# Start phase of the hybrid step kernel: order and priority of normalisation, transposes and the first query projections

A Trainium2 kernel in Tile, reviewed for correctness before it was run.

## The reference

~~~python
import jax, jax.numpy as jnp
from jax import lax
import numpy as np
D_MODEL = 2048
BATCH = 1
SEQ = 512
DEPTH = 1
DEC_BATCH = 8
DEC_SEQ = 4
PAST_LEN = 512
PAGE_SIZE = 128
N_META = 16
D_ATTN = D_MODEL // 2
HEAD_DIM = 128
N_HEADS = D_ATTN // HEAD_DIM
D_CONV = D_MODEL // 2
CONV_WIDTH = 3
Q_BLOCK = 128
RMS_EPS = 1e-6
SB_BIAS_INIT = -7.0
SPLIT_SIZES = (D_ATTN, D_ATTN, D_ATTN, D_ATTN, D_CONV, D_CONV, D_CONV, D_CONV, D_MODEL, D_MODEL)
IN_COLS = sum(SPLIT_SIZES)
kernel_name = "stickbreak_shortconv_parallel_hybrid_step"
def rmsnorm(x, g):
    xf = x.astype(jnp.float32)
    y = xf * lax.rsqrt(jnp.mean(xf * xf, axis=-1, keepdims=True) + RMS_EPS)
    return (y * g.astype(jnp.float32)).astype(x.dtype)
def split_offsets():
    return [int(v) for v in np.cumsum(SPLIT_SIZES)[:-1]]
def stick_breaking(q, k, v, q_pos, k_pos, b_sb):
    z = (jnp.einsum('bqhd,bkhd->bhqk', q, k).astype(jnp.float32) * (HEAD_DIM ** -0.5)
         + b_sb.astype(jnp.float32)[None, :, None, None])
    mask = k_pos[None, :] < q_pos[:, None]
    log_keep = jnp.where(mask, jax.nn.log_sigmoid(-z), 0.0)
    after = lax.cumsum(log_keep, axis=3, reverse=True) - log_keep
    attn = jnp.where(mask, jnp.exp(jax.nn.log_sigmoid(z) + after), 0.0)
    return jnp.einsum('bhqk,bkhd->bqhd', attn.astype(v.dtype), v)
def attend_prompt(q, k, v, b_sb):
    b, t = q.shape[0], q.shape[1]
    nqb = -(-t // Q_BLOCK)
    pad = nqb * Q_BLOCK - t
    qp = jnp.pad(q, ((0, 0), (0, pad), (0, 0), (0, 0)))
    qb = qp.reshape(b, nqb, Q_BLOCK, N_HEADS, HEAD_DIM).transpose(1, 0, 2, 3, 4)
    q_pos = jnp.arange(nqb * Q_BLOCK).reshape(nqb, Q_BLOCK)
    k_pos = jnp.arange(t)
    out = lax.map(lambda a: stick_breaking(a[0], k, v, a[1], k_pos, b_sb), (qb, q_pos))
    return out.transpose(1, 0, 2, 3, 4).reshape(b, nqb * Q_BLOCK, N_HEADS, HEAD_DIM)[:, :t]
def causal_conv(u_ext, w, b):
    length = u_ext.shape[1] - (CONV_WIDTH - 1)
    y = b
    for i in range(CONV_WIDTH):
        y = y + w[i] * u_ext[:, i:i + length]
    return y
def mixer_layer(x, conv_hist, attend, g_pre, w_in, b_sb, b_gate, w_conv, b_conv, w_pa, w_pc, w_out, g_post):
    bsz, t = x.shape[0], x.shape[1]
    h = rmsnorm(x, g_pre)
    q, k, v, ga, cb, cc, ch, gc, ma, mc = jnp.split(h @ w_in, split_offsets(), axis=-1)
    q = q.reshape(bsz, t, N_HEADS, HEAD_DIM)
    k = k.reshape(bsz, t, N_HEADS, HEAD_DIM)
    v = v.reshape(bsz, t, N_HEADS, HEAD_DIM)
    a = attend(q, k, v, b_sb).reshape(bsz, t, D_ATTN) * jax.nn.silu(ga)
    u = cc * ch
    u_ext = jnp.concatenate([conv_hist.astype(u.dtype), u], axis=1)
    c = cb * causal_conv(u_ext, w_conv, b_conv) * jax.nn.silu(gc)
    merged = (jax.nn.sigmoid(ma + b_gate[:D_MODEL]) * (a @ w_pa)
              + jax.nn.sigmoid(mc + b_gate[D_MODEL:]) * (c @ w_pc))
    y = x + rmsnorm(merged @ w_out, g_post)
    return y, k, v, u_ext[:, -(CONV_WIDTH - 1):]
def setup_inputs(seed: int = 0) -> dict:
    key = jax.random.key(seed)
    ks = jax.random.split(key, 20)
    n_pages = PAST_LEN // PAGE_SIZE
    n_used = DEC_BATCH * n_pages
    n_pool = n_used + (n_used + 3) // 4
    perm = jax.random.permutation(ks[0], n_pool)
    page_table = perm[:n_used].reshape(DEC_BATCH, n_pages).astype(jnp.int32)
    nrm = lambda k, s, sc: jax.random.normal(k, s, jnp.float32) * sc
    return {
        "x_prompt": nrm(ks[1], (BATCH, SEQ, D_MODEL), 1.0),
        "x_sample": nrm(ks[2], (DEC_BATCH, DEC_SEQ, D_MODEL), 1.0),
        "cache_k": nrm(ks[3], (DEPTH, n_pool, PAGE_SIZE, N_HEADS, HEAD_DIM), 1.0),
        "cache_v": nrm(ks[4], (DEPTH, n_pool, PAGE_SIZE, N_HEADS, HEAD_DIM), 1.0),
        "state_conv": nrm(ks[5], (DEPTH, DEC_BATCH, CONV_WIDTH - 1, D_CONV), 1.0),
        "page_table": page_table,
        "meta_tokens": nrm(ks[6], (N_META, D_MODEL), 1.0),
        "g_pre": 1.0 + nrm(ks[7], (DEPTH, D_MODEL), 0.02),
        "w_in": nrm(ks[8], (DEPTH, D_MODEL, IN_COLS), D_MODEL ** -0.5),
        "b_sb": SB_BIAS_INIT + nrm(ks[16], (DEPTH, N_HEADS), 0.1),
        "b_gate": nrm(ks[9], (DEPTH, 2 * D_MODEL), 0.02),
        "w_conv": nrm(ks[10], (DEPTH, CONV_WIDTH, D_CONV), CONV_WIDTH ** -0.5),
        "b_conv": nrm(ks[11], (DEPTH, D_CONV), 0.02),
        "w_pa": nrm(ks[12], (DEPTH, D_ATTN, D_MODEL), D_ATTN ** -0.5),
        "w_pc": nrm(ks[13], (DEPTH, D_CONV, D_MODEL), D_CONV ** -0.5),
        "w_out": nrm(ks[14], (DEPTH, D_MODEL, D_MODEL), D_MODEL ** -0.5),
        "g_post": 1.0 + nrm(ks[15], (DEPTH, D_MODEL), 0.02),
    }
def reference(x_prompt, x_sample, cache_k, cache_v, state_conv, page_table, meta_tokens,
              g_pre, w_in, b_sb, b_gate, w_conv, b_conv, w_pa, w_pc, w_out, g_post):
    bsz = x_prompt.shape[0]
    dec_b = x_sample.shape[0]
    meta = jnp.broadcast_to(meta_tokens[None].astype(x_prompt.dtype), (bsz, N_META, D_MODEL))
    xp = jnp.concatenate([meta, x_prompt], axis=1)
    xs = x_sample
    kp_l, vp_l, cp_l, ks_l, vs_l, cs_l = [], [], [], [], [], []
    for l in range(DEPTH):
        lw = (g_pre[l], w_in[l], b_sb[l], b_gate[l], w_conv[l], b_conv[l], w_pa[l], w_pc[l], w_out[l], g_post[l])
        zero_hist = jnp.zeros((bsz, CONV_WIDTH - 1, D_CONV), xp.dtype)
        xp, kp, vp, cp = mixer_layer(xp, zero_hist, attend_prompt, *lw)
        k_past = cache_k[l][page_table].reshape(dec_b, -1, N_HEADS, HEAD_DIM)
        v_past = cache_v[l][page_table].reshape(dec_b, -1, N_HEADS, HEAD_DIM)
        def attend_sample(q, k, v, bias, k_past=k_past, v_past=v_past):
            kf = jnp.concatenate([k_past.astype(k.dtype), k], axis=1)
            vf = jnp.concatenate([v_past.astype(v.dtype), v], axis=1)
            q_pos = k_past.shape[1] + jnp.arange(q.shape[1])
            k_pos = jnp.arange(kf.shape[1])
            return stick_breaking(q, kf, vf, q_pos, k_pos, bias)
        xs, ks_, vs_, cs_ = mixer_layer(xs, state_conv[l], attend_sample, *lw)
        kp_l.append(kp); vp_l.append(vp); cp_l.append(cp)
        ks_l.append(ks_); vs_l.append(vs_); cs_l.append(cs_)
    y_prompt = xp[:, N_META:]
    y_sample = xs
    return (y_prompt, y_sample, jnp.stack(kp_l), jnp.stack(vp_l), jnp.stack(cp_l),
            jnp.stack(ks_l), jnp.stack(vs_l), jnp.stack(cs_l))
_drawn_inputs = setup_inputs
def setup_inputs(seed=0):
    import zlib
    import numpy as np
    out = dict(_drawn_inputs(seed))
    spreads = {}
    factors = {'b_sb': 8.0, 'b_gate': 8.0, 'b_conv': 3.676, 'g_post': 3.875}
    for name, (base, spread) in spreads.items():
        noise = np.random.default_rng([zlib.crc32(name.encode()), seed]).standard_normal(out[name].shape)
        drawn = base * np.exp(spread * noise) if base else spread * noise
        out[name] = __import__('jax').numpy.asarray(drawn.astype(out[name].dtype))
    for name, factor in factors.items():
        out[name] = (out[name] * factor).astype(out[name].dtype)
    return out
~~~

## The kernel before

This version read memory that it had not written, or went out of bounds:

~~~text
RuntimeError: Attempt to read data for sbuf tensor h_hi_87 (id: 12) accessed memory that's partially uninitialized
~~~

Parts that the change does not touch are left out, as marked.

~~~python
from contextlib import ExitStack
import concourse.bass as bass
import concourse.tile as tile
from concourse import mybir
from concourse.masks import make_identity
from concourse._compat import with_exitstack
F32 = mybir.dt.float32
F32R = mybir.dt.float32r
I32 = mybir.dt.int32
AF = mybir.ActivationFunctionType
ALU = mybir.AluOpType
PSUM = bass.MemoryType.PSUM
DRAM = bass.MemoryType.DRAM
P = 128
D = 2048
KD = D // P
NMETA = 16
SEQ = 512
TP = NMETA + SEQ
DB, DT = 8, 4
TS = DB * DT
T = TP + TS
HC = 280
HM = NMETA // 2
ALL = ((0, HC), (HC, T))
QRY = ((HM, HC), (HC + HM, T))
TQ = T - NMETA
HQ = TQ // 2
HU = HQ + 2
PQ = SEQ
XT = ((((128, "p", 0),), ((0, 128, HM),)),
# ... lines 32 to 35 left out
H = 8
DA = 1024
NPG = 4
NPOOL = 40
EPS = 1e-6
DEC1 = 6
SCRATCH = 4096
FIRST = (2, 3, 4, 0, 1)
WARM = (8, 8)
NOW = 4
LNEXP = "natural_log_exp_and_others"
SCALE = P ** -0.5
GATE_Q, GATE_K, GATE_V, GATE_GA = 0, 1024, 2048, 3072
COL_CB, COL_CC, COL_CH, COL_GC, COL_MA, COL_MC = 4096, 5120, 6144, 7168, 8192, 10240
@with_exitstack
def hybrid_step_kernel(
    ctx: ExitStack,
    tc: tile.TileContext,
    x_prompt, x_sample, cache_k, cache_v, state_conv, page_table, meta_tokens,
    g_pre, w_in, b_sb, b_gate, w_conv, b_conv, w_pa, w_pc, w_out, g_post,
    y_prompt, y_sample, k_prompt, v_prompt, conv_prompt, k_sample, v_sample, conv_sample,
):
    nc = tc.nc
    pe, act, dve, pool = nc.tensor, nc.scalar, nc.vector, nc.gpsimd
    xp = x_prompt[0]
    xs = x_sample.rearrange("b t d -> (b t) d")
    yp = y_prompt[0]
    ys = y_sample.rearrange("b t d -> (b t) d")
    win = w_in[0]
    wout = w_out[0]
    kc = cache_k[0].rearrange("n s h d -> n s (h d)")
    vc = cache_v[0].rearrange("n s h d -> n s (h d)")
    const = ctx.enter_context(tc.tile_pool(name="const", bufs=1))
    dram = ctx.enter_context(tc.tile_pool(name="dram", bufs=1, space=DRAM))
    wraw = ctx.enter_context(tc.tile_pool(name="wraw", bufs=5))
    whl = ctx.enter_context(tc.tile_pool(name="whl", bufs=3))
    tok = ctx.enter_context(tc.tile_pool(name="tok", bufs=1))
    ps = ctx.enter_context(tc.tile_pool(name="ps", bufs=1, space=PSUM))
    def mm_ps():
        return ps.tile([P, 512], F32, tag="mm", name="mm", bufs=3)
    def z_ps():
        return ps.tile([P, 512], F32, tag="z", name="z", bufs=3)
    def o_ps():
        return ps.tile([P, 512], F32, tag="o", name="o", bufs=1)
    def t_ps():
        return ps.tile([P, 512], F32, tag="t", name="tp", bufs=1)
    qt_scr = dram.tile([H, P, TQ], F32, name="qt_scr")
    ident = const.tile([P, P], F32, name="ident")
    make_identity(nc, ident)
    eps_c = const.tile([P, 1], F32, name="eps_c")
    dve.memset(eps_c, EPS)
    zero_c = const.tile([P, 1], F32, name="zero_c")
    dve.memset(zero_c, 0.0)
    one_c = const.tile([P, 1], F32, name="one_c")
    dve.memset(one_c, 1.0)
    neg_one = const.tile([P, P], F32R, name="neg_one")
    dve.memset(neg_one.bitcast(F32), -1.0)
    neg_u = const.tile([P, P], F32R, name="neg_u")
    h_hi = tok.tile([P, KD, T], F32R, tag="A", name="h_hi")
    h_lo = tok.tile([P, KD, T], F32R, tag="B", name="h_lo")
    def load_x(xt, i):
        r = 0
        for n, src, r0 in XT[i][0]:
            nc.sync.dma_start(xt[r:r + n, :], {"p": xp, "m": meta_tokens, "s": xs}[src][r0:r0 + n, :])
            r += n
    def rstd_of(eng, out, ss, tmp, n, w=1, later=False):
        v, r, t = (tmp[:n, i * w:(i + 1) * w] for i in range(3))
        eng.tensor_scalar(out=v, in0=ss, scalar1=1.0 / D, scalar2=EPS, op0=ALU.mult, op1=ALU.add)
        act.activation(r, ss, AF.Ln, bias=eps_c[:n], scale=1.0 / D)
        act.activation(r, r, AF.Exp, scale=-0.5)
        def newton(pin=lambda ins: ins):
            pin(eng.tensor_mul(t, r, r))
            pin(eng.tensor_mul(t, t, v))
            pin(eng.tensor_scalar(out=t, in0=t, scalar1=-0.5, scalar2=1.5, op0=ALU.mult, op1=ALU.add))
            pin(eng.tensor_mul(out, r, t))
        if not later:
            newton()
        return newton
    stx = ExitStack()
    sp = stx.enter_context(tc.tile_pool(name="start", bufs=2))
    g_bc = sp.tile([P, D], F32, name="g_bc", bufs=1)
    tri = sp.tile([P, P], F32, name="tri", bufs=1)
    dve.memset(tri, -1.0)
    pool.affine_select(out=tri, in_=tri, pattern=[[-1, P]], compare_op=ALU.is_ge,
                       fill=0.0, base=0, channel_multiplier=1)
    dve.tensor_copy(neg_u, tri)
    act.preload_act_table_set(LNEXP)
    g_row = sp.tile([1, D], F32, name="g_row", bufs=1)
    act.dma_start(g_row, g_pre)
    one_row = sp.tile([1, P], F32, name="one_row", bufs=1)
    dve.memset(one_row, 1.0)
    def warm_up(n):
        pt = t_ps()
        for _ in range(n):
            tc.keep_in_program_order(pe.matmul(pt, lhsT=neg_one, rhs=neg_one.unsqueeze(1).broadcast_to([P, 4, P]),
                                               start=True, stop=True))
    warm_up(WARM[0])
    g_ps = []
    for c, mk in enumerate((mm_ps, mm_ps, mm_ps, z_ps)):
        pt = mk()
        tc.keep_in_program_order(pe.matmul(pt, lhsT=one_row, rhs=g_row[:, c * 512:(c + 1) * 512],
                                           start=True, stop=True))
        g_ps.append(pt)
    def g_copy(c):
        pin(dve.tensor_copy(g_bc[:, c * 512:(c + 1) * 512], g_ps[c]))
    start_ps = [z_ps, z_ps, o_ps, t_ps]
    warm_up(WARM[1])
    pin = tc.keep_in_program_order
    def norm_stats(i):
        n = sum(r[0] for r in XT[i][0])
        xt = sp.tile([P, D], F32, name="xt", bufs=3)[:n]
        load_x(xt, i)
        ss = sp.tile([P, 1], F32, name="ss", bufs=5)[:n]
        sq = sp.tile([P, D], F32, name="sq", bufs=1)[:n]
        rs = sp.tile([P, 1], F32, name="rs", bufs=5)[:n]
        tmp = sp.tile([P, 4], F32, name="rtmp", bufs=5)
        with tc.high_priority():
            act.activation(sq, xt, AF.Square, accum_out=ss)
            newton = rstd_of(dve, rs, ss, tmp, n, later=True)
        return (i, n, xt, rs), newton
    def norm_half(c, x):
        i, n, xt, rs = x
        hn = sp.tile([P, D // 2], F32, name="hn", bufs=4)[:n]
        cs = slice(c * 1024, (c + 1) * 1024)
        pin(dve.scalar_tensor_tensor(out=hn, in0=xt[:, cs], scalar=rs, in1=g_bc[:n, cs],
                                     op0=ALU.mult, op1=ALU.mult))
        low = []
        for kq in range(2):
            pt = start_ps[2 * c + kq]()
            pv = pt[:, :4 * n].rearrange("p (k t) -> p k t", t=n)
            for k in range(4):
                pe.transpose(out=pv[:, k, :], in_=hn[:, (4 * kq + k) * P:(4 * kq + k + 1) * P],
                             identity=ident[:n, :n])
            k0 = 8 * c + 4 * kq
            for r0, r1, t0 in XT[i][1]:
                dst = (slice(None), slice(k0, k0 + 4), slice(t0, t0 + r1 - r0))
                act.copy(h_hi[dst], pv[:, :, r0:r1])
                low.append((h_lo[dst], pv[:, :, r0:r1], h_hi.bitcast(F32)[dst]))
        def lows():
            for x in low:
                pin(dve.tensor_sub(*x))
        return lows
    def weights(srcs, pools=None, later=None):
        units = []
        for s, pl in zip(srcs, pools or [whl] * len(srcs)):
            raw = wraw.tile([P, 8, P], F32, tag="raw", name="raw")
            nc.sync.dma_start(raw, s.rearrange("(k p) c -> p k c", p=P))
            hi = pl.tile([P, 8, P], F32R, tag="hi", name="whi")
            lo = pl.tile([P, 8, P], F32R, tag="lo", name="wlo")
            act.copy(hi, raw)
            if later is None:
                dve.tensor_sub(lo, raw, hi.bitcast(F32))
            else:
                later.append((lo, raw, hi.bitcast(F32)))
            units.append((hi, lo))
        return units
    def gemm_into(outs, units, rhs, ranges):
        nk = 8 * len(units)
        for o, (t0, t1) in zip(outs, ranges):
            for k in range(nk):
                hi, lo = units[k // 8]
                whi, wlo = hi[:, k % 8, :], lo[:, k % 8, :]
                rh, rl = rhs(k)
                for n, (w, r) in enumerate(((whi, rh), (whi, rl), (wlo, rh))):
                    pe.matmul(o, lhsT=w, rhs=r[:, t0:t1],
                              start=(k == 0 and n == 0), stop=(k == nk - 1 and n == 2))
    def gemm(units, rhs, ranges):
        outs = [mm_ps()[:, :t1 - t0] for t0, t1 in ranges]
        gemm_into(outs, units, rhs, ranges)
        return outs
    def win_srcs(c):
        return [win[0:1024, c:c + P], win[1024:2048, c:c + P]]
    def h_rhs(k):
        return h_hi[:, k, :], h_lo[:, k, :]
    def proj(c, ranges):
        return gemm(weights(win_srcs(c)), h_rhs, ranges)
    def qparts(outs):
        return [(o, slice(i * HQ, (i + 1) * HQ)) for i, o in enumerate(outs)]
    def nparts(outs):
        a, b = outs
        return [(a[:, HM:HC], slice(NMETA, NMETA + HQ)), (b[:, HM:HC], slice(NMETA + HQ, T)),
                (a[:, 0:HM], slice(0, HM)), (b[:, 0:HM], slice(HM, NMETA))]
    START = ((HM, HM + 256), (HM + 256, T))
    q_o = {}
    w_low = []
    def low(n=1):
        for _ in range(n):
            pin(dve.tensor_sub(*w_low.pop(0)))
    def q_load(h, pools=None):
        return weights(win_srcs(GATE_Q + h * P), pools, w_low)
    def q_first(h, ws):
        o = mm_ps()[:, :256]
        gemm_into([o], ws, h_rhs, (START[0],))
        qf = sp.tile([P, 256], F32, name="qf", bufs=2)
        act.activation(qf, o, AF.Copy, scale=SCALE)
        pool.dma_start(qt_scr[h][:, 0:256], qf)
    x0, newton0 = norm_stats(0)
    x1, newton1 = norm_stats(1)
    wa = q_load(FIRST[0])
    g_copy(0), g_copy(1)
    newton0(pin)
    l00 = norm_half(0, x0)
    g_copy(2), g_copy(3)
    l01 = norm_half(1, x0)
    newton1(pin)
    l10 = norm_half(0, x1)
    l00()
    low()
    l10()
    x4, newton4 = norm_stats(4)
    wb = q_load(FIRST[1])
    q_first(FIRST[0], wa)
    l11 = norm_half(1, x1)
    l01()
    low()
    l11()
    x2, newton2 = norm_stats(2)
    low()
    newton4(pin)
    l40 = norm_half(0, x4)
    l41 = norm_half(1, x4)
    q_first(FIRST[1], wb)
    l40(), l41()
    wc = q_load(FIRST[2])
    x3, newton3 = norm_stats(3)
    low()
    newton2(pin)
    l20 = norm_half(0, x2)
    low()
    l21 = norm_half(1, x2)
    q_first(FIRST[2], wc)
    l20()
    low()
    l21()
    kept = [q_load(FIRST[3])]
    newton3(pin)
    l30 = norm_half(0, x3)
    low()
    l31 = norm_half(1, x3)
    q_first(FIRST[3], kept[0])
    low()
    l30(), l31()
    kept.append(q_load(FIRST[4], (whl, sp)))
    low(2)
    q_first(FIRST[4], kept[1])
    for h, ws in zip(FIRST[-2:], kept):
        q_o[h] = mm_ps()[:, :START[1][1] - START[1][0]]
        gemm_into([q_o[h]], ws, h_rhs, (START[1],))
    stx.close()
    bsb = const.tile([P, H], F32, name="bsb")
    bg = const.tile([P, 32], F32, name="bg")
    wcv = const.tile([P, 4, 8], F32, name="wcv")
    stc = const.tile([P, 8, 16], F32, name="stc")
    pt_i = const.tile([1, DB * NPG], I32, name="pt_i")
    pool.dma_start(bsb, b_sb.broadcast_to([P, H]))
    pool.dma_start(pt_i, page_table.rearrange("b p -> (b p)").unsqueeze(0))
    with tc.tile_pool(name="tbl", bufs=1) as tp:
        bg_n = tp.tile([32, P], F32, name="bg_n")
        pool.dma_start(bg_n, b_gate.rearrange("o (j p) -> (o j) p", p=P))
        wc_n = tp.tile([32, P], F32, name="wc_n")
        pool.dma_start(wc_n[0:24, :], w_conv.rearrange("o i (j p) -> (o i j) p", p=P))
        pool.dma_start(wc_n[24:32, :], b_conv.rearrange("o (j p) -> (o j) p", p=P))
        st_n = tp.tile([16, DA], F32, name="st_n")
        pool.dma_start(st_n, state_conv.rearrange("o b r c -> (o b r) c"))
        pt = t_ps()
        pe.transpose(out=pt[:, 0:32], in_=bg_n, identity=ident[:32, :32])
        pe.transpose(out=pt[:, 32:64], in_=wc_n, identity=ident[:32, :32])
        for i in range(8):
            pe.transpose(out=pt[:, 64 + 16 * i:80 + 16 * i], in_=st_n[:, i * P:(i + 1) * P],
                         identity=ident[:16, :16])
        act.copy(bg, pt[:, 0:32])
        act.copy(wcv.rearrange("p a b -> p (a b)"), pt[:, 32:64])
        act.copy(stc.rearrange("p a b -> p (a b)"), pt[:, 64:192])
    sg_scr = dram.tile([H, P, TQ], F32, name="sg_scr")
    a_scr = dram.tile([NOW, P, PQ], F32, name="a_scr")
    k_scr = dram.tile([H, P, T], F32, name="k_scr")
    vn_scr = dram.tile([H, TP, P], F32, name="vn_scr")
    v_scr = dram.tile([TS, DA], F32, name="v_scr")
    c_scr = dram.tile([8, P, TQ], F32, name="c_scr")
    gate_scr = dram.tile([KD, P, 2, TQ], F32, name="gate_scr")
    q_scr = dram.tile([TS, DA], F32, name="q_scr")
    z_new = const.tile([TS, DB, H, DT], F32, name="z_new")
    sg_s = const.tile([P, H, TS], F32, name="sg_s")
    def softplus_parts(e, l, r, t, src, bias, neg_bias=None):
        act.activation(e, src, AF.Abs, bias=bias)
        act.activation(e, e, AF.Exp, scale=-1.0)
        act.activation(l, e, AF.Ln, bias=one_c[:e.shape[0]])
        act.activation(r, src, AF.Relu, bias=bias)
        dve.tensor_scalar(out=t, in0=e, scalar1=1.0, scalar2=-1.0, op0=ALU.add, op1=ALU.add)
        dve.tensor_sub(t, e, t)
        dve.tensor_add(r, r, l)
        dve.tensor_add(r, r, t)
    dctx, d3ctx, hctx, nctx = (ExitStack() for _ in range(4))
    dp = dctx.enter_context(tc.tile_pool(name="dec", bufs=1, side="right"))
    z_all = dp.tile([P, NPG, DB, H, DT], F32, name="z_all")
    hp = hctx.enter_context(tc.tile_pool(name="heads", bufs=2, side="right"))
    qs_all = hp.tile([P, H, TS], F32, name="qs_all", bufs=1)
    def split_evac(hi, lo, raw_hi, raw_lo, scale=None):
        if scale is None:
            act.copy(hi, raw_hi)
            dve.tensor_sub(lo, raw_lo, hi.bitcast(F32))
        else:
            act.activation(hi, raw_hi, AF.Copy, scale=scale)
            dve.scalar_tensor_tensor(out=lo, in0=raw_lo, scalar=scale, in1=hi.bitcast(F32),
                                     op0=ALU.mult, op1=ALU.subtract)
    def natural(raw, nat, nat_s):
        pt = t_ps()
        for st in range(4):
            pe.transpose(out=pt[:, st * P:(st + 1) * P], in_=raw[:, st * P:(st + 1) * P], identity=ident)
        act.copy(nat[:, 0:4, :].rearrange("p a b -> p (a b)"), pt)
        pt = t_ps()
        pe.transpose(out=pt[0:16, 0:P], in_=raw[:, 512:TP], identity=ident)
        pe.transpose(out=pt[0:TS, P:2 * P], in_=raw[:, TP:T], identity=ident)
        dve.tensor_copy(nat[0:16, 4, :], pt[0:16, 0:P])
        dve.tensor_copy(nat_s, pt[0:TS, P:2 * P])
    BLK = {}
    for st, g, c0 in ((1, "B", 0), (4, "B", 400), (2, "C", 0), (3, "C", 272), (0, "A", 0)):
        ts = max(NMETA, st * P)
        BLK[st] = (g, c0, TP - ts, ts, min(P, TP - st * P))
    GW = {"A": 512, "B": 416, "C": 416}
    GROUPS = ("B", "C", "A")
    def tiles_of(g):
        return [(st, *BLK[st][1:]) for st in BLK if BLK[st][0] == g]
    def q_proj(h):
        qr = hp.tile([P, TQ], F32, name="qr", bufs=2)
        q0 = 0
        if h in FIRST:
            o = q_o[h] if h in q_o else proj(GATE_Q + h * P, START[1:])[0]
            q0, n = 256, HQ - 256
            blocks = ((o[:, 0:n], slice(q0, HQ)), (o[:, n + HM:], slice(HQ, TQ)))
        else:
            blocks = qparts(proj(GATE_Q + h * P, QRY))
# ... lines 368 to 371 left out
        pt = t_ps()
        pe.transpose(out=pt[0:TS, 0:P], in_=qr[:, PQ:TQ], identity=ident)
        qn = hp.tile([TS, P], F32, name="qn", bufs=1)
        act.copy(qn, pt[0:TS, 0:P])
        pool.dma_start(q_scr[:, h * P:(h + 1) * P], qn)
    def outputs(dst, dst_s, h, nat, nat_s):
        pool.dma_start(dst[0, 0, 0:512, h, :].rearrange("(a p) d -> p a d", p=P), nat[:, 0:4, :])
        pool.dma_start(dst[0, 0, 512:TP, h, :], nat[0:16, 4, :])
        pool.dma_start(dst_s[0, :, :, h, :].rearrange("b t d -> (b t) d"), nat_s)
    def k_split(pl, kr):
        khi = pl.tile([P, T], F32R, name="khi")
        klo = pl.tile([P, T], F32R, name="klo")
        split_evac(khi, klo, kr, kr)
        return khi, klo
    def v_split(pl, vn):
        vhi = pl.tile([P, 5, P], F32R, name="vhi", bufs=1)
        vlo = pl.tile([P, 5, P], F32R, name="vlo", bufs=1)
# ... lines 389 to 391 left out
    def k_proj(h):
        o = proj(GATE_K + h * P, ALL)
        kr = hp.tile([P, T], F32, name="raw", bufs=2)
        for ob, s in nparts(o):
            act.copy(kr[:, s], ob)
        kn = hp.tile([P, 5, P], F32, name="nat", bufs=1)
        ks = hp.tile([TS, P], F32, name="ks", bufs=1)
        natural(kr, kn, ks)
        outputs(k_prompt, k_sample, h, kn, ks)
        zz = z_ps()[0:TS, 0:TS]
        pe.matmul(zz, lhsT=kr[:, TP:T], rhs=qs_all[:, h, :], start=True, stop=True)
        act.activation(z_new[:, :, h, :], zz.rearrange("p (b t) -> p b t", t=DT), AF.Identity,
                       bias=bsb[0:TS, h:h + 1])
        return kr
    def v_proj(h, pl=None):
        o = proj(GATE_V + h * P, ALL)
        vr = hp.tile([P, T], F32, name="raw", bufs=2)
        for ob, s in nparts(o):
            act.copy(vr[:, s], ob)
        vn = hp.tile([P, 5, P], F32, name="nat", bufs=1)
        vs = hp.tile([TS, P], F32, name="ks", bufs=1)
# ... lines 413 to 420 left out
    def attend(pl, h, khi, klo, vhi, vlo, qr):
        qhi = pl.tile([P, T], F32R, name="qhi")
        qlo = pl.tile([P, T], F32R, name="qlo")
# ... lines 424 to 426 left out
        for g in GROUPS:
            zt = z_ps()[:, :GW[g]]
            for st, c0, n, ts, m in tiles_of(g):
# ... lines 430 to 432 left out
                for i, (l, r) in enumerate(((khi, qhi), (khi, qlo), (klo, qhi))):
                    pe.matmul(zt[:m, c0:c0 + n], lhsT=l[:, s0:s0 + m], rhs=r[:, ts:ts + n],
                              start=(c0 == 0 and i == 0), stop=(i == 2), skip_group_check=True)
            gt[g] = zt
        def tl(name, g, dt=F32):
            return pl.tile([P, GW[g]], dt, name=name + str(GW[g]), bufs=1 if g == "A" else 2)
# ... lines 439 to 475 left out
        for g in GROUPS:
            zt = gt[g]
            for st, c0, n, ts, m in tiles_of(g):
# ... lines 479 to 482 left out
                for i, (o, l, x) in enumerate(ops):
                    pe.matmul(o, lhsT=l, rhs=x, start=False, stop=(i == len(ops) - 1), skip_group_check=True)
        for g in GROUPS:
            zt = gt[g]
            A = tl("e", g)
# ... lines 488 to 491 left out
            for st, c0, n, ts, m in tiles_of(g):
                for i, (l, x) in enumerate(((vhi, ahi), (vhi, alo), (vlo, ahi))):
                    pe.matmul(ot[:, ts - NMETA:ts - NMETA + n], lhsT=l[:m, st, :], rhs=x[:m, c0:c0 + n],
                              start=False, stop=(g == GROUPS[-1] and i == 2), skip_group_check=True)
        return ot
    def head_now(h):
        qr = hp.tile([P, TQ], F32, name="qr", bufs=2)[:, 0:PQ]
# ... lines 499 to 507 left out
        at = np_.tile([P, PQ], F32, name="at", bufs=1)
        act.copy(at, ot)
        pool.dma_start(a_scr[h], at)
    def head_later(h):
# ... lines 512 to 521 left out
    def decode_steps():
        units = [(hf, b) for hf in range(2) for b in range(DB)]
        for said, part in (("part", units[:DEC1]), ("logits", units[DEC1:])):
            with tc.tile_pool(name="dec1", bufs=2, side="right") as d1:
                for hf, b in part:
                    cs = slice(hf * 512, (hf + 1) * 512)
                    qts = []
                    for i in range(2):
                        qt = d1.tile([P, 2, 512], F32, name="qb", bufs=3)
                        r0 = b * DT + 2 * i
                        pool.dma_start(qt, q_scr[r0:r0 + 2, cs].unsqueeze(0).broadcast_to([P, 2, 512]))
                        qts.append(qt)
                    for pg in range(NPG):
                        kt = d1.tile([P, 512], F32, name="kpage", bufs=3)
                        page_load(kt, kc, b, pg, cs)
                        for i, qt in enumerate(qts):
                            pr = d1.tile([P, 2, 512], F32, name="pr", bufs=2)
# ... lines 539 to 541 left out
                            if n:
                                for t in range(n):
                                    for h in range(4):
                                        junk = d1.tile([P, P], F32, name="junk", bufs=1)
# ... lines 546 to 553 left out
        BHT = DB * H * DT
# ... lines 555 to 565 left out
        with tc.tile_pool(name="dec2", bufs=1, side="right") as d2:
            def tl(name, n=1):
                return d2.tile([P, n * BHT], F32, name=name)
            e, l, r, t = tl("de", 4), tl("dl", 4), tl("dr", 4), tl("dt", 4)
            S = tl("dS")
# ... lines 571 to 580 left out
            pn = z_ps()[:TS, :BHT]
            pe.matmul(pn, lhsT=neg_u.bitcast(F32)[:TS, :TS], rhs=rn, start=True, stop=True)
            dve.tensor_add(zn, pn, zn)
            act.activation(zn, zn, AF.Exp)
            mask_new(zn)
            yield
            for pg in reversed(range(NPG)):
                rp = r[:, pg * BHT:(pg + 1) * BHT]
                pz = z_ps()[:, :BHT]
                pe.matmul(pz, lhsT=neg_u.bitcast(F32), rhs=rp, start=True, stop=False)
                pe.matmul(pz, lhsT=neg_one.bitcast(F32), rhs=S, start=False, stop=True)
                dve.tensor_add(flat(z_all[:, pg]), pz, flat(z_all[:, pg]))
                act.activation(flat(A_all[:, pg]), flat(z_all[:, pg]), AF.Exp)
# ... lines 594 to 596 left out
        d3 = d3ctx.enter_context(tc.tile_pool(name="dec3", bufs=1, side="right"))
        An = zn.rearrange("p (b x) -> p b x", b=DB)
        vflat = d3.tile([TS, DA], F32, name="v_new")
        pool.dma_start(vflat, v_scr)
        for g in range(2):
            for hf in range(2):
                cs = slice(hf * 512, (hf + 1) * 512)
                po = t_ps()
                for pg in range(NPG + 1):
                    if pg < NPG:
                        vts = []
                        for j in range(4):
                            vt = d3.tile([P, 512], F32, name="vpage", bufs=8)
# ... lines 610 to 613 left out
                    for j in range(4):
# ... lines 615 to 617 left out
                        else:
                            lhs, rhs = An[:, bb, :], vflat[:, cs]
                        pe.matmul(po[32 * j:32 * (j + 1), :], lhsT=lhs, rhs=rhs, start=(pg == 0),
                                  stop=(pg == NPG), tile_position=(0, 32 * j), skip_group_check=True)
                    if pg < NPG:
                        yield
                ob = d3.tile([P, 512], F32, name="ob")
                act.copy(ob, po)
                pt = t_ps()
                for hh in range(4):
                    pe.transpose(out=pt[:, hh * P:(hh + 1) * P], in_=ob[:, hh * P:(hh + 1) * P], identity=ident)
                for hh in range(4):
                    h = 4 * hf + hh
# ... lines 631 to 651 left out
    np_ = nctx.enter_context(tc.tile_pool(name="now", bufs=2))
# ... lines 653 to 662 left out
    ttp = tctx.enter_context(tc.tile_pool(name="tt", bufs=1))
    t_hi = [ttp.tile([P, 8, HU], F32R, name=f"t_hi{i}") for i in range(3)]
    t_lo = [ttp.tile([P, 8, HU], F32R, name=f"t_lo{i}") for i in range(3)]
    h_f, l_f = h_hi.bitcast(F32), h_lo.bitcast(F32)
    def blk(x, i, j):
        return x[:, 8 * i:8 * i + 8, (j + 1) * HC - HU:(j + 1) * HC]
    def t_split(hi, lo, x):
        act.copy(hi, x)
        dve.tensor_sub(lo, x, hi.bitcast(F32))
    with tc.tile_pool(name="tsum", bufs=2, side="right") as tsp:
        r1 = tsp.tile([P, 8, HU], F32, name="r1", bufs=1)
        for c in range(0, 8, 2):
            def part(x, *ij):
                return (blk(x, *ij) if ij else x)[:, c:c + 2]
            r, x, y = part(r1), *(tsp.tile([P, 2, HU], F32, name=n) for n in "xy")
# ... lines 678 to 689 left out
        for c in range(0, 8, 2):
            t_split(blk(h_hi, 0, 1)[:, c:c + 2], blk(h_lo, 0, 1)[:, c:c + 2], r1[:, c:c + 2])
    hctx.close()
    def w_load(src):
        raw = wraw.tile([P, 8, P], F32, tag="raw", name="raw")
        nc.sync.dma_start(raw, src.rearrange("(k p) c -> p k c", p=P))
        return raw
    def w_split(x):
        hi = whl.tile([P, 8, P], F32R, tag="hi", name="whi")
        lo = whl.tile([P, 8, P], F32R, tag="lo", name="wlo")
        act.copy(hi, x)
        dve.tensor_sub(lo, x, hi.bitcast(F32))
        return hi, lo
# ... lines 703 to 706 left out
    def pair(c, n):
# ... lines 708 to 710 left out
        def rb(i, j):
            return lambda k: (h_hi[:, 8 * i + k, slice(*hs[j])], h_lo[:, 8 * i + k, slice(*hs[j])])
        def rt(i):
            return lambda k: (t_hi[i][:, k, HU - n:HU], t_lo[i][:, k, HU - n:HU])
        def product(o, w, rhs, start, stop):
            hi, lo = w
            for k in range(8):
                rh, rl = rhs(k)
                for m, (l, r) in enumerate(((hi, rh), (hi, rl), (lo, rh))):
                    pe.matmul(o, lhsT=l[:, k, :], rhs=r, start=(start and k == 0 and m == 0),
                              stop=(stop and k == 7 and m == 2), skip_group_check=True)
        x, q, y = mm_ps()[:, :n], mm_ps()[:, :n], o_ps()[:, :n]
        s = sp2.tile([P, 8, P], F32, name="s")
        def tmp(name):
            return sp2.tile([P, HU], F32, name=name)[:, :n]
# ... lines 726 to 731 left out
        s5 = tmp("s5")
        act.copy(s5, q)
        product(x, w_split(w12), rb(1, 0), False, True)
        s2 = tmp("s2")
        act.copy(s2, y)
        yield 0, 0, x
        dve.tensor_add(w21, w21, w11)
# ... lines 739 to 750 left out
    gp = gctx.enter_context(tc.tile_pool(name="gates", bufs=2))
    sp2 = gctx.enter_context(tc.tile_pool(name="sums", bufs=1))
    UP, US = PQ + 2, DB * (DT + 2)
    def by_query(m, half):
        return slice(half * HQ, (half + 1) * HQ)
    def conv_pair(i):
        def cv(name):
            return [gp.tile([P, 2, HU], F32, tag=name, name=name, bufs=3) for _ in range(2)]
        cc = cv("cv")
        for m, half, b in pair(COL_CC + i * P, HU):
            act.copy(cc[m][:, half, :], b)
        dec_group()
        us_ = [gp.tile([P, UP + US], F32, name="u", bufs=2) for _ in range(2)]
# ... lines 764 to 777 left out
        for m in range(2):
            u, ii = us_[m], i + m
            up = u[:, 0:UP]
            us = u[:, UP:].rearrange("p (b t) -> p b t", t=DT + 2)
            act.copy(us[:, :, 0:2], stc[:, ii, :].rearrange("p (b r) -> p b r", r=2))
            y = gp.tile([P, 2, HU], F32, tag="cv", name="cv", bufs=3).rearrange("p a b -> p (a b)")[:, 0:TQ]
            for yv, uv, sl in ((y[:, 0:PQ], up, lambda q: (slice(None), slice(q, q + PQ))),
# ... lines 785 to 791 left out
            lt = gp.tile([P, 18], F32, name="lt", bufs=1)
            act.copy(lt[:, 0:2], up[:, PQ:PQ + 2])
            act.copy(lt[:, 2:18].rearrange("p (b r) -> p b r", r=2), us[:, :, DT:DT + 2])
            pt = t_ps()
            pe.transpose(out=pt[0:18, 0:P], in_=lt, identity=ident)
            ln = gp.tile([18, P], F32, name="ln", bufs=1)
            act.copy(ln, pt[0:18, 0:P])
            pool.dma_start(conv_prompt[0, 0, :, ii * P:(ii + 1) * P], ln[0:2, :])
            pool.dma_start(conv_sample.rearrange("o b r c -> (o b r) c")[:, ii * P:(ii + 1) * P], ln[2:18, :])
# ... lines 801 to 812 left out
    def q_tile(name):
        return gp.tile([P, 2, HU], F32, tag="cv", name=name, bufs=3).rearrange("p a b -> p (a b)")[:, 0:TQ]
# ... lines 815 to 836 left out
    QH = ((0, HQ), (HQ, TQ))
    g3ctx, cctx, mctx = (ExitStack() for _ in range(3))
    g3 = g3ctx.enter_context(tc.tile_pool(name="g3", bufs=4))
    c_hl = tok.tile([P, KD, TQ], F32R, tag="A", name="c_hl")
    a_hl = tok.tile([P, KD, TQ], F32R, tag="B", name="a_hl")
    cp = cctx.enter_context(tc.tile_pool(name="later", bufs=1))
    for k in range(8):
        cr = g3.tile([P, 2, TQ], F32, tag="gt", name="cr")[:, 0, :]
# ... lines 845 to 849 left out
    def sg_load(h):
        sg = g3.tile([P, 2, TQ], F32, tag="gt", name="sg")
        nc.sync.dma_start(sg[:, 0, 0:PQ], sg_scr[h][:, 0:PQ])
        return sg
    def head_here(h):
        kr = cp.tile([P, T], F32, name="kr")
        nc.sync.dma_start(kr, k_scr[h])
        vn = cp.tile([P, 5, P], F32, name="vn")
        nc.sync.dma_start(vn[:, 0:4, :], vn_scr[h][0:512].rearrange("(a p) d -> p a d", p=P))
        nc.sync.dma_start(vn[0:16, 4, :], vn_scr[h][512:TP])
        qr = cp.tile([P, PQ], F32, name="qr")
# ... lines 861 to 863 left out
    HERE = {0: 4, 3: 5, 6: 6, 9: 7}
    for j in range(KD):
# ... lines 866 to 874 left out
        gt = g3.tile([P, 2, TQ], F32, tag="gt", name="gt")[:, 1, :]
# ... lines 876 to 885 left out
    mp = mctx.enter_context(tc.tile_pool(name="merged", bufs=1))
    m1 = tok.tile([P, KD, TQ], F32R, tag="A", name="m1")
    m2 = mp.tile([P, KD, TQ], F32R, name="m2")
    for j in range(KD):
        cs = slice(j * P, (j + 1) * P)
        gt = g3.tile([P, 2, TQ], F32, tag="gt", name="gt")
# ... lines 892 to 898 left out
    def region(pool_, tag, name):
        t = pool_.tile([P, KD, TQ], F32R, tag=tag, name=name).bitcast(F32).rearrange("p a b -> p (a b)")
# ... lines 901 to 904 left out
    def finish(op, og, x, ss, n, npool):
        s1 = op.tile([P, 1], F32, name="ss", bufs=2)[:n]
        rs = op.tile([P, 1], F32, name="rs", bufs=2)[:n]
        tmp = op.tile([P, 3], F32, name="rtmp", bufs=2)
        with tc.high_priority():
            dve.reduce_sum(s1, ss, axis=mybir.AxisListType.X)
            rstd_of(dve, rs, s1, tmp, n)
        for c in range(4):
# ... lines 913 to 916 left out
            else:
                t = op.tile([P, CW], F32, tag="gpt", name="scaled", bufs=2)[:n]
# ... lines 919 to 922 left out
    CW = 512
    SPLIT, R = 288, 96
    tc.keep_in_program_order(act.preload_act_table_set(LNEXP))
    with tc.tile_pool(name="outp", bufs=2) as op:
# ... lines 927 to 929 left out
        ssq = op.tile([P, 3, KD], F32, name="ssq", bufs=1)[:R]
        for j in range(KD):
            cs = slice(j * P, (j + 1) * P)
            gpt = op.tile([P, CW], F32, tag="gpt", name="gpt", bufs=2)[:R, :P]
# ... lines 934 to 938 left out
            orw = op.tile([P, SPLIT], F32, name="orw", bufs=2)
            act.copy(orw, o)
            pt = z_ps()
            for i in range(nt):
                pe.transpose(out=pt[:R, i * P:(i + 1) * P], in_=orw[:, i * R:(i + 1) * R], identity=ident)
            sq = g3.tile([P, 2, TQ], F32, tag="gt", name="sqa")[:R, 0, :P]
            for i in range(nt):
# ... lines 946 to 951 left out
        def out_weights(u, c):
            raw = wraw.tile([P, 2, CW], F32, tag="raw", name="raw")
            nc.sync.dma_start(raw, wout[2 * u * P:2 * (u + 1) * P, c * CW:(c + 1) * CW]
                              .rearrange("(k p) c -> p k c", p=P))
            hi = whl.tile([P, 2, CW], F32R, tag="hi", name="whi")
            lo = whl.tile([P, 2, CW], F32R, tag="lo", name="wlo")
            act.copy(hi, raw)
            dve.tensor_sub(lo, raw, hi.bitcast(F32))
            return [(hi[:, k, :], lo[:, k, :]) for k in range(2)]
        xb = [rb[:, i, :] for i in range(2)]
        PSB = ((mm_ps, mm_ps), (z_ps, z_ps), (mm_ps, z_ps), (o_ps, t_ps))
        ROWS = (SPLIT + P, SPLIT)
        og = [[], []]
        ssq = op.tile([P, 2, 4], F32, name="ssqb", bufs=1)
        for c in range(4):
            cs = slice(c * CW, (c + 1) * CW)
            gpt = op.tile([P, CW], F32, tag="gpt", name="gpt", bufs=2)
# ... lines 969 to 976 left out
            for u in range(0, 8, step):
                ws = [w for v in range(u, u + step) for w in out_weights(v, c)]
                for i in range(2):
                    for kk, (whi, wlo) in enumerate(ws):
                        k = 2 * u + kk
                        mh, ml = (x[:, ROWS[i]:ROWS[i] + P] for x in m_rhs(k))
                        for q, (l, r) in enumerate(((mh, whi), (mh, wlo), (ml, whi))):
                            pe.matmul(po[i], lhsT=l, rhs=r, start=(k == 0 and q == 0),
                                      stop=(k == KD - 1 and q == 2))
            for i in range(2):
                sq = g3.tile([P, 2, TQ], F32, tag="gt", name="sqb")[:, 0, :CW]
                with tc.high_priority():
                    act.activation(sq, po[i], AF.Square, accum_out=ssq[:, i, c:c + 1])
                dve.tensor_mul(po[i], po[i], gpt)
                og[i].append(po[i])
        for i in range(2):
            r0 = ROWS[i]
            np_ = min(r0 + P, PQ) - r0
            for cs in finish(op, og[i], xb[i], ssq[:, i, :], P, 1):
                nc.sync.dma_start(yp[r0:r0 + np_, cs], xb[i][:np_, cs])
            if np_ < P:
                nc.sync.dma_start(ys, xb[i][np_:, :])
    mctx.close()
    g3ctx.close()
_INS = ["x_prompt", "x_sample", "cache_k", "cache_v", "state_conv", "page_table", "meta_tokens",
        "g_pre", "w_in", "b_sb", "b_gate", "w_conv", "b_conv", "w_pa", "w_pc", "w_out", "g_post"]
_OUTS = [(1, SEQ, D), (DB, DT, D), (1, 1, TP, H, P), (1, 1, TP, H, P), (1, 1, 2, DA),
         (1, DB, DT, H, P), (1, DB, DT, H, P), (1, DB, 2, DA)]
def kernel(**inputs):
# ... lines 1006 to 1010 left out
    for name in _INS:
        a = _np.ascontiguousarray(inputs[name])
        arrays[f"in_{name}"] = a
        args.append(nc.dram_tensor(f"in_{name}", a.shape, mybir.dt.from_np(a.dtype), kind="ExternalInput").ap())
    for i, shape in enumerate(_OUTS):
        args.append(nc.dram_tensor(f"out_{i}", shape, F32, kind="ExternalOutput").ap())
    with tile.TileContext(nc, schedule_with_timeline_sim=True) as tc:
        hybrid_step_kernel(tc, *args)
    r = _run(nc, [arrays], core_ids=[0])
    return tuple(r.results[0][f"out_{i}"] for i in range(len(_OUTS)))
~~~

## The change

The start phase normalises five row tiles, transposes them into the split operands `h_hi` and `h_lo`, and overlaps this with the first query projections over the first 256 prompt columns. The change moves the first `q_first` call to after both halves of row tiles 0 and 1 have been normalised and their low parts written. It also raises the priority of the transposes and of the copies into `h_hi`, so that each tile becomes available to the matmuls sooner. Low parts of the weights are still produced one at a time by `low()`, between the pinned vector operations.

~~~diff
--- before.py
+++ after.py
@@ -162,15 +162,17 @@
         low = []
         for kq in range(2):
             pt = start_ps[2 * c + kq]()
             pv = pt[:, :4 * n].rearrange("p (k t) -> p k t", t=n)
-            for k in range(4):
-                pe.transpose(out=pv[:, k, :], in_=hn[:, (4 * kq + k) * P:(4 * kq + k + 1) * P],
-                             identity=ident[:n, :n])
+            with tc.high_priority():
+                for k in range(4):
+                    pe.transpose(out=pv[:, k, :], in_=hn[:, (4 * kq + k) * P:(4 * kq + k + 1) * P],
+                                 identity=ident[:n, :n])
             k0 = 8 * c + 4 * kq
             for r0, r1, t0 in XT[i][1]:
                 dst = (slice(None), slice(k0, k0 + 4), slice(t0, t0 + r1 - r0))
-                act.copy(h_hi[dst], pv[:, :, r0:r1])
+                with tc.high_priority():
+                    act.copy(h_hi[dst], pv[:, :, r0:r1])
                 low.append((h_lo[dst], pv[:, :, r0:r1], h_hi.bitcast(F32)[dst]))
         def lows():
             for x in low:
                 pin(dve.tensor_sub(*x))
@@ -243,13 +245,13 @@
     low()
     l10()
     x4, newton4 = norm_stats(4)
     wb = q_load(FIRST[1])
-    q_first(FIRST[0], wa)
     l11 = norm_half(1, x1)
     l01()
     low()
     l11()
+    q_first(FIRST[0], wa)
     x2, newton2 = norm_stats(2)
     low()
     newton4(pin)
     l40 = norm_half(0, x4)
~~~

## The check

The check is the build for the chip, then a run in the instruction-level simulator with its race detector on. The run must end, and the outputs must be finite and agree with the reference within bounds. The ways it can end:

A. it passes
B. a data race: two accesses to the same memory (SBUF, PSUM or DRAM) that nothing orders, a PSUM bank conflict among them
C. a semaphore race: a wait that different increments can meet, or an increment or clear that is not ordered with a wait and can change what the wait sees
D. deadlock or hang: instructions wait on each other for ever, whether the build finds the cycle, the simulator stops, or the run times out
E. NaN or inf turns up in an output or on the way
F. wrong values: finite, but they differ from the reference by more than the check allows
G. a read of memory that was never written or still holds another tile's data, or an access out of bounds
H. the build refuses the kernel: no space, an operand or instruction that the hardware rules do not allow, or a check of the builder such as low-precision accumulation
I. the chip stops the program with an error

## The review, before the run

**The reported fault.** `START[0]` is columns 8 to 264. Tile 0 fills 8 to 136 (`((0, 128, HM),)`). Tile 1 should fill 136 to 264, though its `XT` row is not shown. Previously `q_first(FIRST[0], wa)` preceded `l11 = norm_half(1, x1)`, so `h_hi[:, 8:16, 136:264]` was unwritten. That matches the "partially uninitialized" message at k = 8. Now `l11`, `l01()` and `l11()` all precede it, so `h_hi` and `h_lo` are complete for k = 0..15 over those columns. Closed.

**Weight low parts.** `q_load` passes `w_low` as `later`, so `wlo` is written only when `low()` pops its entry. Each load appends two entries, and each `low()` pops one from the front. `gemm_into` reads both units: `hi, lo = units[k // 8]`, with `(wlo, rh)` as the third product. Tracing the queue:

- `wa` loaded: [wa0, wa1]. `low()` after `l00()` writes wa0.
- `wb` loaded: [wa1, wb0, wb1]. `low()` after `l01()` writes wa1.
- `q_first(FIRST[0], wa)`: both low parts exist. Safe; the move closes this hole too.
- `low()` after `norm_stats(2)` writes wb0. The queue is [wb1].
- `q_first(FIRST[1], wb)`: for k = 8..15 it reads wb1's `lo`, which **no instruction has written yet**.
- `wc` loaded: [wb1, wc0, wc1]. The next `low()`, after `norm_stats(3)`, finally writes wb1, after its reader in program order.

The pattern repeats. `q_first(FIRST[2], wc)` runs with wc1 pending, and `q_first(FIRST[3], kept[0])` runs with its second unit pending. Of the projections after `FIRST[0]`, only the last, preceded by `low(2)`, is right.

Nothing rescues the read. Dependencies follow traced order, so the later `tensor_sub` becomes a write after a read and cannot feed those matmuls. `pin` orders the vector instructions among themselves and does not pull the subtraction ahead of the matmul.

`whl` has three buffers for tag `lo`: wa0, wa1 and wb0 take them, and wb1 would reuse an earlier slot. The matmul therefore meets memory its own tile has not written, either empty or still holding an earlier weight tile. The simulator refuses both.

The preceding version had the same read-before-write on wa1, wb1 and later units, yet reached the `h_hi` read error. The build therefore apparently does not reject the pattern. There, the `h_hi` read at k = 8, n = 0 came before the `wlo` read at n = 2 and hid it.

**Slots and deadlock.**
- wb1's `hi` needs wa0's slot, now released later. Its ACT copy is not pinned, and the `h_hi` copies that `q_first(FIRST[0])` needs are independent of it.
- `norm_half(1, x1)` needs the single `o` and `t` banks held by tile 0. `l01()` frees them, and the pinned `hn` operation before it does not need those banks.
- The `z` tag has three banks. `g_copy(3)` and `l00()` release them in time for tile 1.
- No cycle found.

**Priority change.** `tc.high_priority()` alters order among ready work only. Transpose to copy, copy to subtraction, and bank reuse are all still tracked through tiles. No race found.

**PSUM flags.** Each transpose group writes disjoint columns of its own bank and accumulates nothing. `q_first` opens one group with `start=(k == 0 and n == 0)`. Safe.

**Numerics.** The three-product split is unchanged.

**Least trusted place:** `q_first(FIRST[1], wb)` with only one `low()` between it and the previous projection.

Chances: A 2%, B 1%, C 1%, D 4%, E 2%, F 3%, G 84%, H 2%, I 1%.

Forecast: G

## The result

The version read memory that it had not written, or went out of bounds.

~~~text
RuntimeError: Attempt to read data for sbuf tensor wlo_237 (id: 47) accessed memory that's potentially conflicting with
  - wlo_151 (line 186, id: 30)
~~~

## The repair

A later version passed the same check. Against the failing version:

~~~diff
--- before.py
+++ after.py
@@ -227,62 +227,64 @@
         return weights(win_srcs(GATE_Q + h * P), pools, w_low)
     def q_first(h, ws):
         o = mm_ps()[:, :256]
         gemm_into([o], ws, h_rhs, (START[0],))
         qf = sp.tile([P, 256], F32, name="qf", bufs=2)
         act.activation(qf, o, AF.Copy, scale=SCALE)
         pool.dma_start(qt_scr[h][:, 0:256], qf)
     x0, newton0 = norm_stats(0)
     x1, newton1 = norm_stats(1)
-    wa = q_load(FIRST[0])
+    ws = q_load(FIRST[0])
     g_copy(0), g_copy(1)
     newton0(pin)
     l00 = norm_half(0, x0)
     g_copy(2), g_copy(3)
     l01 = norm_half(1, x0)
     newton1(pin)
     l10 = norm_half(0, x1)
     l00()
     low()
     l10()
-    x4, newton4 = norm_stats(4)
-    wb = q_load(FIRST[1])
     l11 = norm_half(1, x1)
     l01()
     low()
     l11()
-    q_first(FIRST[0], wa)
+    x4, newton4 = norm_stats(4)
+    q_first(FIRST[0], ws)
+    ws = q_load(FIRST[1])
     x2, newton2 = norm_stats(2)
     low()
     newton4(pin)
     l40 = norm_half(0, x4)
+    low()
     l41 = norm_half(1, x4)
-    q_first(FIRST[1], wb)
-    l40(), l41()
-    wc = q_load(FIRST[2])
+    l40()
+    q_first(FIRST[1], ws)
+    ws = q_load(FIRST[2])
     x3, newton3 = norm_stats(3)
-    low()
     newton2(pin)
     l20 = norm_half(0, x2)
+    l41()
     low()
     l21 = norm_half(1, x2)
-    q_first(FIRST[2], wc)
     l20()
     low()
     l21()
+    q_first(FIRST[2], ws)
     kept = [q_load(FIRST[3])]
     newton3(pin)
     l30 = norm_half(0, x3)
     low()
     l31 = norm_half(1, x3)
+    l30()
+    low()
+    l31()
     q_first(FIRST[3], kept[0])
-    low()
-    l30(), l31()
     kept.append(q_load(FIRST[4], (whl, sp)))
     low(2)
     q_first(FIRST[4], kept[1])
     for h, ws in zip(FIRST[-2:], kept):
         q_o[h] = mm_ps()[:, :START[1][1] - START[1][0]]
         gemm_into([q_o[h]], ws, h_rhs, (START[1],))
     stx.close()
     bsb = const.tile([P, H], F32, name="bsb")
     bg = const.tile([P, 32], F32, name="bg")
~~~

## Which parts matter

Each of these was run through the same check:

- only the part of the repair at lines 277 to 279 (from `q_first(FIRST[3], kept[0])`) of the failing version: read memory that it had not written, or went out of bounds, as before
- the repair without its part at lines 247 to 248 (from `x4, newton4 = norm_stats(4)`) of the failing version: was refused by the build ("  line 1023, in kernel: with tile.TileContext(nc, schedule_with_timeline_sim=True) as tc:")
- the repair without its part at lines 272 to 272 (from `kept = [q_load(FIRST[3])]`) of the failing version: produced NaN or inf ("NonfiniteError: qt_scr_72 has 32768 nan elements, 50%")
- the repair without its part at lines 277 to 279 (from `q_first(FIRST[3], kept[0])`) of the failing version: read memory that it had not written, or went out of bounds, as before

## Why

**The fault.** `q_load` calls `weights(..., w_low)`. For each of its two units this emits the copy into `hi` but only appends the subtraction that writes `lo`. `low()` emits one appended subtraction, taken from the front of the list. `gemm_into` reads both units' `lo` in its third product, `(wlo, rh)`.

Call the units of `wa` and `wb` wa0, wa1, wb0 and wb1. In code order of the failing version:

- `wa` is loaded, and the `low()` after `l00()` writes wa0.
- `wb` is loaded, and the `low()` after `l01()` writes wa1.
- `q_first(FIRST[0], wa)` finds both low parts written.
- The `low()` after tile 2's stats, `norm_stats(2)`, writes wb0.
- `q_first(FIRST[1], wb)` reads wb1's `lo` from k = 8, n = 2 on. Nothing above it writes that `lo`.
- `wc` is loaded, and the `low()` after `norm_stats(3)` writes wb1, too late.

A write traced after its reader can only wait for that reader; it cannot feed it.

**How the message arises.** `whl` holds three `lo` tiles. wa0, wa1 and wb0 fill them, so wb1 must reuse a slot.

The ids agree if they count SBUF tiles in the order of the `tile()` calls. From `h_hi` = 12 in the earlier message, `h_lo` to `one_row` take 13 to 17 and two `norm_stats` calls take 18 to 27. wa0's raw, hi and lo are then 28, 29 and 30. wa1 takes 31 to 33, three `hn` tiles 34 to 36 and `norm_stats(4)` 37 to 41. wb0 takes 42 to 44, and wb1's lo is 47.

So wlo_237 (id 47) is wb1 and wlo_151 (id 30) is wa0. The matmul read bytes that still belonged to wa0. The counting rule is inferred, but both ids land on it.

**What the change did.** Moving `q_first(FIRST[0], wa)` removed the `h_hi` fault and an unwritten wa1. The late wb1 was already there, behind the earlier stop.

**The repair.** Both versions append ten subtractions and pop ten; only the positions differ. The repair has two pops between each load and its `q_first`, so the list is empty at every load. By the code, three changes put the late writes before their readers:

- For `FIRST[1]`, a `low()` is added after `l40` is made.
- For `FIRST[2]`, the `low()` after `norm_stats(3)` goes, and `q_first` moves below `l21()`.
- For `FIRST[3]`, `q_first` moves below the `low()` that used to follow it.

This cures the missing write; it does not silence the check.

**What the runs show.**

- The part at 277 to 279 alone still fails in this class, as expected, since `FIRST[1]` and `FIRST[2]` stay wrong.
- The repair without that part also fails in this class, as expected, since the second unit of `FIRST[3]` is then late.
- Without the part at 272, `q_first(FIRST[2], ws)` is missing altogether. The 32768 NaN elements equal 128 × 256, one head's first block in `qt_scr`. This is a different fault, made by the omission.
- Without the part at 247 to 248, the old loads stay beside the new ones, and two extra entries shift the list. The build refused it, but the printed text gives only the `TileContext` line, so the reason is open.

Renaming to `ws` has nothing to do with the fault. Whether moving `q_load(FIRST[1])`, `norm_stats(4)`, `l40()`, `l41()`, `l30()` and `l31()` was needed is not run separately. The two `tc.high_priority()` blocks stay in the passing version.

## On a chip

It would do harm: by the code, the matmul is ordered before the subtraction that writes wb1, so it would multiply by bytes left in that slot, here wa0's low part. No error need be raised, and the correction term of that projection would be finite but wrong. This rests on the code and the tool message; whether the error would exceed the bounds is not shown.

## The review in hindsight

The review was right, and the step that decided it was tracing `w_low` entry by entry. It reached "The queue is [wb1]." just before `q_first(FIRST[1], wb)`, and it named the exact tile that the ids point to.

It also read the earlier `h_hi` stop as hiding a second fault of the same kind, and did not treat that repaired read as the whole story.

One phrase was looser than its own count allowed: "either empty or still holding an earlier weight tile". It had just placed wa0, wa1 and wb0 in the three slots, so an empty slot was not available. The message names wa0.

Its remark that `FIRST[2]` and `FIRST[3]` repeat the pattern agrees, for `FIRST[3]`, with the run of the repair without lines 277 to 279, though no tile name is printed for that run. `FIRST[2]` alone was not run.

## What to carry to other kernels

When writes are put in a list and emitted later, go to each reader and check that its own entry has been popped by then; equal totals of appends and pops do not show this. When a change moves a reader to cure one unwritten read, trace the same list through every later reader, since the first stop can hide others. Here the failing and the passing version make the same ten pops, and only their places differ.
